# A change to a kernel

A Trainium2 kernel in Tile. Each change is traced through the code before it is run; then its result is given, and at the end why.

## The inputs

From the reference program:

~~~python
D_MODEL = 2048
BATCH = 1
SEQ = 256
DEPTH = 2
N_EVEN = (DEPTH + 1) // 2
N_ODD = DEPTH // 2
DN_ALPHA = (2.0 * DEPTH) ** 0.25
DN_BETA = (8.0 * DEPTH) ** -0.25
LN_EPS = 1e-5
CS_BLOCK = 128
POOL_WIDTH = D_MODEL // 2
POOL_WINDOWS = (2, 4, 8, 16)
POOL_GROUPS = len(POOL_WINDOWS)
POOL_GROUP_DIM = POOL_WIDTH // POOL_GROUPS
SB_HEADS = 8
SB_HEAD_DIM = (D_MODEL - POOL_WIDTH) // SB_HEADS
SB_WIDTH = SB_HEADS * SB_HEAD_DIM
SB_BLOCK = 128
EVEN_IN = POOL_WIDTH + 3 * SB_WIDTH
EVEN_MIX = POOL_WIDTH + SB_WIDTH
SGU_WIDTH = D_MODEL
SGU_GROUPS = 8
SGU_GROUP_DIM = SGU_WIDTH // SGU_GROUPS
SGU_CHUNK = 128
ODD_IN = 2 * SGU_WIDTH
FFN_DIM = 5632
N_EXPERTS = 8
TOP_K = 2
EXPERT_DIM = 1408
kernel_name = 'hybrid_pool_stickbreak_sgu_moe_deepnorm'
_first_inputs = setup_inputs
_narrow_inputs = setup_inputs
~~~

The reference program's inputs, by name, type and shape:

~~~text
x: float32 [1, 256, 2048]
even_w_in: float32 [1, 2048, 4096]
even_pool_w: float32 [1, 4, 256, 256]
even_pool_scale: float32 [1, 1024]
even_w_out: float32 [1, 2048, 2048]
even_ln1_g: float32 [1, 2048]
even_ln1_b: float32 [1, 2048]
even_ffn_w_gu: float32 [1, 2048, 11264]
even_ffn_w_down: float32 [1, 5632, 2048]
even_ln2_g: float32 [1, 2048]
even_ln2_b: float32 [1, 2048]
odd_w_in: float32 [1, 2048, 4096]
odd_sgu_ln_g: float32 [1, 2048]
odd_sgu_ln_b: float32 [1, 2048]
odd_sgu_w: float32 [1, 8, 128, 128]
odd_sgu_b: float32 [1, 8, 128]
odd_w_out: float32 [1, 2048, 2048]
odd_ln1_g: float32 [1, 2048]
odd_ln1_b: float32 [1, 2048]
odd_router: float32 [1, 2048, 8]
odd_moe_w_gu: float32 [1, 8, 2048, 2816]
odd_moe_w_down: float32 [1, 8, 1408, 2048]
odd_ln2_g: float32 [1, 2048]
odd_ln2_b: float32 [1, 2048]
~~~

## The kernel

This version passes the check below. Parts that the changes do not touch are left out, as marked.

~~~python
import math
from contextlib import ExitStack
import numpy as np
import concourse.bass as bass
import concourse.tile as tile
from concourse import mybir
F32 = mybir.dt.float32
F32R = mybir.dt.float32r
BF16 = mybir.dt.bfloat16
I32 = mybir.dt.int32
AF = mybir.ActivationFunctionType
ALU = mybir.AluOpType
AX = mybir.AxisListType
P = 128
D = 2048
KC = D // P
NT = 2
CB = 512
NCB = D // CB
WINDOWS = (2, 4, 8, 16)
NEXP = 8
FF_BLOCKS = 5632 // CB
EXP_W = (512, 512, 384)
EXP_KC = 1408 // P
ALPHA = 4.0 ** 0.25
# ... lines 26 to 40 stand in the diff
    i = np.arange(P)
    c[:, C_IDENT:C_IDENT + P] = np.eye(P)
    c[:, C_NSUF:C_NSUF + P] = np.where(i[:, None] >= i[None, :], -1.0, 0.0)
    c[:, C_NONE:C_NONE + P] = -1.0
    c[:, C_NEG:C_NEG + P] = np.where(i[:, None] >= i[None, :], -1e30, 0.0)
    c[:, C_LT:C_LT + P] = i[:, None] < i[None, :]
    c[:, C_ONE:C_ONE + P] = 1.0
    c[:, C_IOTA1:C_IOTA1 + P] = i[None, :] + 1
    c[:, C_IOTA8:C_IOTA8 + NEXP] = np.arange(NEXP)[None, :] - NEXP
    pos = np.arange(2 * P)
    for g, w in enumerate(WINDOWS):
        cnt = np.minimum(pos + 1, w).astype(np.float32)
        s, t = pos[:, None], pos[None, :]
        m = np.where((s <= t) & (s > t - w), np.float32(1.0) / cnt[None, :], np.float32(0.0))
        m = (m - np.eye(2 * P, dtype=np.float32)).astype(np.float32)
        o = C_BAND + g * 384
# ... lines 57 to 59 left out
class Trunk:
    def __init__(self, ctx, tc, i, out):
        self.ctx, self.tc, self.nc, self.i, self.out = ctx, tc, tc.nc, i, out
    def pool(self, name, bufs=1, side=None, space=None):
        kw = {} if space is None else {"space": space}
        return self.tc.tile_pool(name=name, bufs=bufs, side=side, **kw)
    def acc(self):
        return self.pacc.tile([P, CB], F32, tag="acc", name="acc")
    def ps(self):
# ... lines 69 to 98 stand in the diff
    def transpose4(self, src, n=4):
        ps = self.ps()
# ... lines 101 to 118 stand in the diff
    def rstd(self, stats):
        nc, s = self.nc, self.psm
        mv = s.tile([P, 2], F32, tag="mv", name="mv", bufs=4)
        nc.vector.bn_aggr(mv, stats)
        v = s.tile([P, 1], F32, tag="lnv", name="lnv", bufs=4)
        y = s.tile([P, 1], F32, tag="lny", name="lny", bufs=4)
        q = s.tile([P, 1], F32, tag="lnq", name="lnq", bufs=4)
        nc.vector.tensor_scalar(v, mv[:, 1:2], EPS, None, ALU.add)
        nc.vector.tensor_scalar(y.bitcast(I32), v.bitcast(I32), -0.5, RSQRT_MAGIC, ALU.mult, ALU.add)
        for _ in range(3):
            nc.vector.scalar_tensor_tensor(q, y, v, y, ALU.mult, ALU.mult)
# ... lines 130 to 135 stand in the diff
        v.scalar_tensor_tensor(x if out is None else out, x, rstd, B, ALU.mult, ALU.add)
    def add_stats(self, t, n, acc, stats, first):
        nc = self.nc
        hs = self.h[t][:, n * CB:(n + 1) * CB]
        if first:
            nc.vector.scalar_tensor_tensor(hs, hs, ALPHA, acc, ALU.mult, ALU.add)
        else:
# ... lines 143 to 160 stand in the diff
            xh, xl = xT[t, k // 8]
            return xh[:, k % 8, :], xl[:, k % 8, :]
        return lhs
# ... lines 164 to 196 stand in the diff
                    for t in range(NT):
                        v[t] = self.unit("v", F32, [P, 1024])
                if 2 <= n < 6:
# ... lines 200 to 207 stand in the diff
                        tok = pa.tile([P, CB], F32, tag="tok", name="tok", bufs=2)
                        nc.scalar.mul(tok, acc, 1.0 / math.sqrt(P) if n % 2 == 0 else 1.0)
                        ps = self.transpose4(tok).rearrange("p (c t) -> p c t", c=4)
                        nc.vector.tensor_copy(qk[n][:, :, t * P:(t + 1) * P], ps)
                    else:
                        p = pa.tile([P, CB], F32, tag="p", name="p", bufs=3)
                        nc.scalar.copy(p, acc)
# ... lines 215 to 219 left out
        def mlhs(k, t):
# ... lines 221 to 223 left out
    def attention(self, half, qT, kT, v):
        nc, pa = self.nc, self.pa
        if self.mixA is None:
            self.mixA = {t: (self.unit("mAh"), self.unit("mAl")) for t in range(NT)}
        W = 3 * P
        for hl in range(4):
            head = half * 4 + hl
            Z = self.ps()
            mm = nc.tensor.matmul
            mm(Z[:, 0:256], kT[:, hl, 0:P], qT[:, hl, :], start=True, stop=False, skip_group_check=True)
            mm(Z[:, 256:W], kT[:, hl, P:], qT[:, hl, P:], start=False, stop=False, skip_group_check=True)
            mm(Z[:, 0:P], self.identb, self.negm, start=False, stop=False, skip_group_check=True)
            mm(Z[:, 256:W], self.identb, self.negm, start=False, stop=False, skip_group_check=True)
            L = pa.tile([P, W], F32, tag="attL", name="attL", bufs=2)
            nc.scalar.activation(L, Z[:, :W], AF.Abs)
# ... lines 239 to 246 stand in the diff
            hs = slice(head * P, (head + 1) * P)
            mm(O[:, 0:256], v[0][:, hs], a[:, 0:256], start=True, stop=False, skip_group_check=True)
            mm(O[:, P:256], v[1][:, hs], a[:, 256:W], start=False, stop=True, skip_group_check=True)
            for t in range(NT):
                hi, lo = self.mixA[t]
                self.split_evac(O[:, t * P:(t + 1) * P], hi[:, head, :], lo[:, head, :])
    def pool_mixer(self, n, t):
        nc, pa = self.nc, self.pa
        mm = nc.tensor.matmul
        if self.mixP is None:
            self.mixP = {}
        if t not in self.mixP:
            self.mixP[t] = (self.unit("mPh"), self.unit("mPl"))
        hi, lo = self.mixP[t]
        for gl in range(2):
            g = n * 2 + gl
            bo = g * 384
            ps = self.ps()
            for c in range(2):
                cs = slice(gl * 256 + c * P, gl * 256 + (c + 1) * P)
# ... lines 267 to 269 left out
                else:
                    mm(o, self.p[0][:, cs], self.band[:, bo + P:bo + 256], start=c == 0, stop=False,
                       skip_group_check=True)
                    mm(o, self.p[1][:, cs], self.band[:, bo + 256:bo + 384], start=False, stop=True,
                       skip_group_check=True)
# ... lines 275 to 277 left out
            for d in range(2):
                for c in range(2):
                    mm(y[:, d * P:(d + 1) * P], self.poolw[:, g, c, d * P:(d + 1) * P], dT[:, c, :],
                       start=d == 0 and c == 0, stop=c == 1, skip_group_check=True)
            for d in range(2):
# ... lines 283 to 286 left out
                nc.vector.scalar_tensor_tensor(lo[:, ch, :], ys, sc, hi[:, ch, :].bitcast(F32),
                                               ALU.mult, ALU.subtract)
    def out_proj(self, w, lhs, g, b):
        stats = [self.stats_tile() for _ in range(NT)]
        for n in range(NCB):
            groups = [(*self.load_split(w[n, kg], 4, CB), 4) for kg in range(4)]
            if n == NCB - 1:
                G, B = self.load_gb(g, b)
            for t in range(NT):
# ... lines 296 to 302 stand in the diff
        with self.pool("ffn", side="right") as pf:
            def gate_up(j):
                accs = {}
                hT = {}
                for u in range(2):
                    groups = [(*self.load_split(i["even_ffn_gu"][j, u, kg], 4, CB), 4) for kg in range(4)]
                    for t in range(NT):
                        accs[u, t] = self.block(groups, lhs, t)
                        if u == 1:
                            hT[t] = self.swiglu(pf, accs[0, t], accs[1, t], CB, 4, "f")
                return hT
            def down(j, hT, last):
                groups = [(*self.load_split(i["even_ffn_down"][j, n], 4, CB), 4) for n in range(NCB)]
                order = [(t, n) for t in range(NT) for n in range(NCB)] if last else \
                        [(t, n) for n in range(NCB) for t in range(NT)]
                G = B = None
                if last:
                    G, B = self.load_gb(i["even_ln2_g"], i["even_ln2_b"])
                for t, n in order:
                    acc = self.block([groups[n]], lambda k, t: (hT[t][0][:, k, :], hT[t][1][:, k, :]), t)
                    self.add_stats(t, n, acc, stats[t] if last else None, j == 0)
                return G, B
# ... lines 325 to 330 stand in the diff
            G, B = down(FF_BLOCKS - 1, prev, True)
# ... lines 332 to 338 stand in the diff
        hi = pf.tile([P, 4, P], F32R, tag="hTh", name="hTh", bufs=4)
        lo = pf.tile([P, 4, P], F32R, tag="hTl", name="hTl", bufs=4)
# ... lines 341 to 347 stand in the diff
        with self.pool("sgu", side="right") as pg:
            wT = pg.tile([P, 8, P], F32, tag="sguw", name="sguw", bufs=1)
            bB = pg.tile([P, 8, P], F32, tag="sgub", name="sgub", bufs=1)
            v = {(t, hf): pg.tile([P, 1024], F32, tag="sguv", name="sguv", bufs=4)
                 for t in range(NT) for hf in range(2)}
            mT = {}
            stats = [self.stats_tile() for _ in range(NT)]
            G = B = None
            for n in range(8):
                groups = [(*self.load_split(i["odd_w_in"][n, kg], 4, CB), 4) for kg in range(4)]
                if n == 1:
                    nc.sync.dma_start(wT, i["odd_sgu_w"].rearrange("p (g t) -> p g t", g=8))
# ... lines 360 to 365 stand in the diff
                    acc = self.block(groups, lhs, t)
                    if n < 4:
                        vs = v[t, n // 2][:, (n % 2) * CB:(n % 2 + 1) * CB]
                        nc.scalar.activation(vs, acc, AF.Gelu_apprx_tanh)
                        nc.vector.bn_stats(stats[t][:, n, :], vs)
                        if n == 3:
                            mean, rstd = self.rstd(stats[t])
                            for q in range(4):
                                vs = v[t, q // 2][:, (q % 2) * CB:(q % 2 + 1) * CB]
                                self.ln_apply(vs, mean, rstd, G[q], B[q])
                                ps = self.ps()
                                for j in range(4):
                                    c = q * 4 + j
                                    nc.tensor.matmul(ps[:, j * P:(j + 1) * P],
                                                     v[t, q // 2][:, (c % 8) * P:(c % 8 + 1) * P],
                                                     wT[:, c // 2, :], start=True, stop=True)
                                if q % 2 == 0:
                                    mT[t, q // 2] = self.unit("mT", F32)
                                nc.vector.tensor_tensor(
                                    mT[t, q // 2][:, (q % 2) * 4:(q % 2) * 4 + 4, :].rearrange(
                                        "p (g c) t -> p g c t", c=2),
                                    ps.rearrange("p (g c t) -> p g c t", g=2, c=2),
                                    bB[:, q * 2:q * 2 + 2, :].unsqueeze(2).to_broadcast([P, 2, 2, P]),
                                    ALU.add)
                    else:
                        q = n - 4
# ... lines 392 to 398 stand in the diff
                            mix[t, q // 2] = (self.unit("mxh"), self.unit("mxl"))
                        hi, lo = mix[t, q // 2]
                        self.split_evac(m, hi[:, cs, :], lo[:, cs, :])
        return self.lhs_of(mix)
    def moe(self, stats, G, B):
        nc, tc, i = self.nc, self.tc, self.i
        with self.pool("moe", side="right") as pm:
            self.pm = pm
            router = pm.tile([P, KC, NEXP], F32, tag="router", name="router", bufs=1)
            nc.sync.dma_start(router, i["odd_router"].rearrange("p (k e) -> p k e", k=KC))
# ... lines 409 to 438 stand in the diff
                if t == 1:
                    mm(pp[:, :NEXP], self.c[:, C_ONE:C_ONE + P], sel[0], start=False, stop=True)
                pos1[t] = pm.tile([P, NEXP], F32, tag="pos1", name="pos1", bufs=2)
                nc.vector.scalar_tensor_tensor(pos1[t], pp[:, :NEXP], 1.0, sel[t], ALU.add, ALU.mult)
            cnt = self.ps()
            mm(cnt[:, :NEXP], self.c[:, C_ONE:C_ONE + P], sel[0], start=True, stop=False)
            mm(cnt[:, :NEXP], self.c[:, C_ONE:C_ONE + P], sel[1], start=False, stop=True)
# ... lines 446 to 492 stand in the diff
        def small(tag, w=NEXP):
            return s.tile([P, w], F32, tag=tag, name=tag, bufs=2)
        logits = small("logits")
        vec.tensor_copy(logits, lg[:, :NEXP])
        m8 = small("m8")
        vec.max(m8, logits)
        eq = small("eq")
        i8 = self.c[:, C_IOTA8:C_IOTA8 + NEXP]
        idx = small("idx", 1)
        ohs = []
        for r in range(2):
            if r == 0:
                vec.tensor_scalar(eq, logits, m8[:, 0:1], None, ALU.is_equal)
# ... lines 506 to 510 left out
            vec.tensor_scalar(oh, i8, idx, None, ALU.is_equal)
            ohs.append(oh)
# ... lines 513 to 515 left out
        vec.tensor_tensor(ex, m8[:, 1:2], m8[:, 0:1], ALU.subtract)
        nc.scalar.activation(ex, ex, AF.Exp)
        vec.tensor_scalar(w1, ex, 1.0, None, ALU.add)
        vec.reciprocal(w1, w1)
        vec.tensor_tensor(w2, ex, w1, ALU.mult)
        sel = small("sel")
        gates = small("gates")
        vec.tensor_tensor(sel, ohs[0], ohs[1], ALU.add)
# ... lines 524 to 570 stand in the diff
            for u in range(2):
                groups = []
                for kg in range(4):
                    if b < 2:
                        src = i["odd_moe_gu"][e, b * 2 + u, kg]
                    else:
                        src = i["odd_moe_gu2"][e, u, kg]
                    groups.append((*self.load_split(src, 4, w), 4))
# ... lines 579 to 587 stand in the diff
            groups = []
            for kg, kc in enumerate((4, 4, 3)):
                src = i["odd_moe_down"][e, n][:, kg * 4 * CB:kg * 4 * CB + kc * CB]
# ... lines 591 to 597 stand in the diff
                ps = self.ps()
# ... lines 599 to 620 stand in the diff
        for t in range(NT):
            nc.sync.dma_start(self.h[t], i["x"][t * P:(t + 1) * P, :])
# ... lines 623 to 634 stand in the diff
    with ExitStack() as ctx:
        Trunk(ctx, tc, i, out).build()
def pack_cols(w, cols, kgroups, width):
    kc = w.shape[0] // (P * kgroups)
    v = np.stack([w[:, c:c + width] for c in cols])
    v = v.reshape(len(cols), kgroups, kc, P, width)
    return np.ascontiguousarray(v.transpose(0, 1, 3, 2, 4)).reshape(len(cols), kgroups, P, kc * width)
def layouts(x, even_w_in, even_pool_w, even_pool_scale, even_w_out, even_ln1_g, even_ln1_b,
            even_ffn_w_gu, even_ffn_w_down, even_ln2_g, even_ln2_b,
            odd_w_in, odd_sgu_ln_g, odd_sgu_ln_b, odd_sgu_w, odd_sgu_b, odd_w_out,
            odd_ln1_g, odd_ln1_b, odd_router, odd_moe_w_gu, odd_moe_w_down,
            odd_ln2_g, odd_ln2_b):
    a = {}
    x2 = np.ascontiguousarray(x[0])
# ... lines 649 to 653 left out
    a["even_w_in"] = pack_cols(even_w_in[0], cols, 4, CB)
    a["even_pool_w"] = np.ascontiguousarray(
        even_pool_w[0].reshape(4, 2, P, 256).transpose(2, 0, 1, 3)).reshape(P, 4 * 2 * 256)
    a["even_pool_scale"] = np.ascontiguousarray(even_pool_scale[0].reshape(8, P).T)
    wo = pack_cols(even_w_out[0], range(0, D, CB), 4, CB)
    a["even_w_out"] = np.ascontiguousarray(wo[:, [2, 3, 0, 1]])
    for n, v in (("even_ln1_g", even_ln1_g), ("even_ln1_b", even_ln1_b), ("even_ln2_g", even_ln2_g),
                 ("even_ln2_b", even_ln2_b), ("odd_ln1_g", odd_ln1_g), ("odd_ln1_b", odd_ln1_b),
                 ("odd_ln2_g", odd_ln2_g), ("odd_ln2_b", odd_ln2_b),
                 ("odd_sgu_ln_g", odd_sgu_ln_g), ("odd_sgu_ln_b", odd_sgu_ln_b)):
        a[n] = np.ascontiguousarray(v[0])
    ff = FF_BLOCKS * CB
    cols = [c for j in range(FF_BLOCKS) for c in (j * CB, ff + j * CB)]
    a["even_ffn_gu"] = pack_cols(even_ffn_w_gu[0], cols, 4, CB).reshape(FF_BLOCKS, 2, 4, P, 4 * CB)
# ... lines 668 to 673 stand in the diff
    a["odd_router"] = np.ascontiguousarray(
        odd_router[0].reshape(KC, P, NEXP).transpose(1, 0, 2)).reshape(P, KC * NEXP)
    ed = EXP_KC * P
    gu = odd_moe_w_gu[0]
    a["odd_moe_gu"] = np.stack([pack_cols(gu[x], [0, ed, CB, ed + CB], 4, CB) for x in range(NEXP)])
    a["odd_moe_gu2"] = np.stack([pack_cols(gu[x], [2 * CB, ed + 2 * CB], 4, EXP_W[2]) for x in range(NEXP)])
    wd = odd_moe_w_down[0].reshape(NEXP, EXP_KC, P, NCB, CB)
    a["odd_moe_down"] = np.ascontiguousarray(wd.transpose(0, 3, 2, 1, 4)).reshape(NEXP, NCB, P, EXP_KC * CB)
    return a
def build_nc(shapes):
# ... lines 684 to 686 left out
    out = nc.dram_tensor("out_0_dram", (NT * P, D), F32, kind="ExternalOutput").ap()
# ... lines 688 to 696 left out
~~~

## The check

Each version is built for the chip and then run in the instruction-level simulator with its race detector on. The run must end, and the outputs must be finite and agree with the reference within bounds. A version can fail by a data race, a semaphore race, a deadlock, NaN or inf, wrong values, a read of memory that it has not written, or a refusal by the build. The simulator fills memory that was never written with NaN and refuses most reads of bytes that still belong to an earlier tile. Tile gives a tile its slot at its first write; tiles of one tag take their slots in the order in which the code first writes them, while other ready work may be reordered; a deadlock over slots is found when the kernel is built. The race detector takes semaphore waits and drains, with what follows from them, as order. Queue order serves between TensorE's matmuls and transposes, except in the row-tile case below; on another engine it does not order a compute instruction's write after an earlier compute instruction's read, whatever the distance. It also counts as data races, when nothing orders them, two engines on one PSUM bank and 32-partition quadrant, reads included; two matmuls from different row tiles of one tiling mode into one bank and quadrant; and two Pool instructions in which different Q7 cores both read or both write the same 16 partitions, the cores being counted from each operand's start partition. A wait on an engine's compute instruction covers its earlier compute instructions. Most reads of SBUF or PSUM bytes last written under another tensor's name are refused, padding included.

## Change 1, to the kernel above

~~~diff
--- before.py
+++ after.py
@@ -26,15 +26,15 @@
 EPS = 1e-5
 RSQRT_MAGIC = float(0x5F3759DF)
 C_IDENT = 0
-C_NSUF = 128
-C_NONE = 256
-C_NEG = 384
-C_LT = 512
-C_ONE = 640
-C_IOTA1 = 768
-C_IOTA8 = 896
-C_MAIN = 904
-C_BAND = C_MAIN
+C_LT = 128
+C_ONE = 256
+C_IOTA1 = 384
+C_IOTA8 = 512
+C_MAIN = 520
+C_NSUF = C_MAIN
+C_NONE = C_NSUF + 128
+C_NEG = C_NONE + 128
+C_BAND = C_NEG + 128
 C_ALL = C_BAND + 4 * 384
 def make_consts():
     c = np.zeros((P, C_ALL), np.float32)
@@ -69,30 +69,38 @@
         return self.pps.tile([P, CB], F32, tag="ps", name="ps")
     def unit(self, name, dt=F32R, shape=None):
         return self.punit.tile(shape or [P, 8, P], dt, tag="unit", name=name)
-    def load_split(self, src, kc, w):
+    def load_split(self, src, kc, w, parts=1):
         nc = self.nc
         raw = self.praw.tile([P, kc, w], F32, tag="raw", name="raw")
-        nc.sync.dma_start(raw, src.rearrange("p (k n) -> p k n", k=kc))
         wh = self.pw.tile([P, kc, w], F32R, tag="wh", name="wh")
         wl = self.pw.tile([P, kc, w], F32R, tag="wl", name="wl")
-        nc.scalar.copy(wh, raw)
-        nc.vector.tensor_tensor(wl, raw, wh.bitcast(F32), ALU.subtract)
+        src = src.rearrange("p (k n) -> p k n", k=kc)
+        step = kc // parts
+        for q in range(0, kc, step):
+            qs = slice(q, q + step)
+            nc.sync.dma_start(raw[:, qs, :], src[:, qs, :])
+            nc.scalar.copy(wh[:, qs, :], raw[:, qs, :])
+            nc.vector.tensor_tensor(wl[:, qs, :], raw[:, qs, :], wh[:, qs, :].bitcast(F32), ALU.subtract)
         return wh, wl
     def mm3(self, acc, xh, xl, wh, wl, first, last):
         mm = self.nc.tensor.matmul
         mm(acc, xh, wh, start=first, stop=False)
         mm(acc, xh, wl, start=False, stop=False)
         mm(acc, xl, wh, start=False, stop=last)
+    def blocks(self, groups, lhs, tiles, w=CB):
+        accs = {t: self.acc() for t in tiles}
+        n = sum(g[2] for g in groups)
+        k0 = 0
+        for wh, wl, kc in groups:
+            for t in tiles:
+                for j in range(kc):
+                    k = k0 + j
+                    xh, xl = lhs(k, t)
+                    self.mm3(accs[t][:, :w], xh, xl, wh[:, j, :], wl[:, j, :], k == 0, k == n - 1)
+            k0 += kc
+        return accs
     def block(self, groups, lhs, t, w=CB):
-        acc = self.acc()
-        n = sum(g[2] for g in groups)
-        k = 0
-        for wh, wl, kc in groups:
-            for j in range(kc):
-                xh, xl = lhs(k, t)
-                self.mm3(acc[:, :w], xh, xl, wh[:, j, :], wl[:, j, :], k == 0, k == n - 1)
-                k += 1
-        return acc
+        return self.blocks(groups, lhs, [t], w)[t]
     def split_evac(self, src, hi, lo):
         self.nc.scalar.copy(hi, src)
         self.nc.vector.tensor_tensor(lo, src, hi.bitcast(F32), ALU.subtract)
@@ -101,18 +109,12 @@
         for j in range(n):
             self.nc.tensor.transpose(ps[:, j * P:(j + 1) * P], src[:, j * P:(j + 1) * P], self.ident)
         return ps
-    def load_gb(self, g, b, units=False):
+    def load_gb(self, g, b):
         res = []
         for v in (g, b):
-            if units:
-                ts = [self.unit("gb", F32, [P, D // 2]) for _ in range(2)]
-                for k, u in enumerate(ts):
-                    self.nc.sync.dma_start(u, v[k * (D // 2):(k + 1) * (D // 2)].partition_broadcast(P))
-                res.append([ts[n // 2][:, (n % 2) * CB:(n % 2 + 1) * CB] for n in range(NCB)])
-            else:
-                r = self.praw.tile([P, D], F32, tag="raw", name="gb")
-                self.nc.sync.dma_start(r, v.partition_broadcast(P))
-                res.append([r[:, n * CB:(n + 1) * CB] for n in range(NCB)])
+            r = self.praw.tile([P, D], F32, tag="raw", name="gb")
+            self.nc.sync.dma_start(r, v.partition_broadcast(P))
+            res.append([r[:, n * CB:(n + 1) * CB] for n in range(NCB)])
         return res
     def stats_tile(self):
         return self.psm.tile([P, NCB, 6], F32, tag="stats", name="stats", bufs=4)
@@ -130,6 +132,10 @@
             nc.vector.tensor_scalar(q, q, -0.5, 1.5, ALU.mult, ALU.add)
             nc.vector.tensor_tensor(y, y, q, ALU.mult)
         return mv[:, 0:1], y
+    def nmr(self, mean, rstd):
+        r = self.psm.tile([P, 1], F32, tag="nmr", name="nmr", bufs=4)
+        self.nc.vector.scalar_tensor_tensor(r, mean, -1.0, rstd, ALU.mult, ALU.mult)
+        return r
     def ln_apply(self, x, mean, rstd, G, B, out=None):
         v = self.nc.vector
         v.scalar_tensor_tensor(x, x, mean, G, ALU.subtract, ALU.mult)
@@ -143,18 +149,32 @@
             nc.vector.tensor_tensor(hs, hs, acc, ALU.add)
         if stats is not None:
             nc.vector.bn_stats(stats[:, n, :], hs)
-    def ln_to_lhs(self, t, stats, G, B, xT):
+    def ln_to_lhs(self, t, stats, which, xT):
+        nc = self.nc
         mean, rstd = self.rstd(stats)
+        gc, bc = self.lncols[:, 2 * which, :], self.lncols[:, 2 * which + 1, :]
         for half in range(2):
             xh = self.unit("xh")
             xl = self.unit("xl")
             for q in range(2):
                 n = half * 2 + q
                 hs = self.h[t][:, n * CB:(n + 1) * CB]
-                self.ln_apply(hs, mean, rstd, G[n], B[n])
+                nc.vector.tensor_scalar(hs, hs, mean, rstd, ALU.subtract, ALU.mult)
                 ps = self.transpose4(hs).rearrange("p (c t) -> p c t", c=4)
-                self.split_evac(ps, xh[:, q * 4:q * 4 + 4, :], xl[:, q * 4:q * 4 + 4, :])
+                f = self.pln.tile([P, 4, P], F32, tag="lnT", name="lnT")
+                for j in range(4):
+                    c = n * 4 + j
+                    nc.scalar.activation(f[:, j, :], ps[:, j, :], AF.Identity, bias=bc[:, c:c + 1],
+                                         scale=gc[:, c:c + 1])
+                self.split_evac(f, xh[:, q * 4:q * 4 + 4, :], xl[:, q * 4:q * 4 + 4, :])
             xT[t, half] = (xh, xl)
+    def finish_h(self, G, B):
+        v = self.nc.vector
+        for t in range(NT):
+            for n in range(NCB):
+                hs = self.h[t][:, n * CB:(n + 1) * CB]
+                v.tensor_tensor(hs, hs, G[n], ALU.mult)
+                v.tensor_tensor(hs, hs, B[n], ALU.add)
     @staticmethod
     def lhs_of(xT):
         def lhs(k, t):
@@ -164,33 +184,44 @@
     def even_mixer(self):
         nc, i = self.nc, self.i
         xT = {}
-        for t in range(NT):
-            for half in range(2):
-                xh, xl = self.unit("x0h"), self.unit("x0l")
-                raw = self.praw.tile([P, 8, P], F32, tag="raw", name="xraw")
-                nc.sync.dma_start(raw, i["xT"][t, half].rearrange("p (k n) -> p k n", k=8))
-                self.split_evac(raw, xh, xl)
-                xT[t, half] = (xh, xl)
+        first = []
+        def load_x(t, half):
+            xh, xl = self.unit("x0h"), self.unit("x0l")
+            raw = self.praw.tile([P, 8, P], F32, tag="raw", name="xraw")
+            nc.sync.dma_start(raw, i["xT"][t, half].rearrange("p (k n) -> p k n", k=8))
+            for q in range(2):
+                qs = slice(q * 4, q * 4 + 4)
+                self.split_evac(raw[:, qs, :], xh[:, qs, :], xl[:, qs, :])
+            xT[t, half] = (xh, xl)
+        for kg in range(4):
+            if kg % 2 == 0:
+                load_x(0, kg // 2)
+            first.append((*self.load_split(i["even_w_in"][0, kg], 4, CB, parts=2 if kg == 0 else 1), 4))
+            if kg % 2 == 0:
+                load_x(1, kg // 2)
+        self.load_consts()
         lhs = self.lhs_of(xT)
         with self.pool("att", side="right") as pa:
             self.pa = pa
-            self.band = pa.tile([P, 4 * 384], F32, tag="band", name="band", bufs=1)
+            self.ca = pa.tile([P, C_ALL - C_MAIN], F32, tag="ca", name="ca", bufs=1)
+            self.band = self.ca[:, C_BAND - C_MAIN:]
+            self.nsuf = self.ca[:, 0:P]
+            self.none = self.ca[:, P:2 * P]
             self.poolw = pa.tile([P, 4, 2, 256], F32, tag="poolw", name="poolw", bufs=1)
             self.pscale = pa.tile([P, 8], F32, tag="pscale", name="pscale", bufs=1)
             self.negm = pa.tile([P, P], BF16, tag="negm", name="negm", bufs=1)
             self.identb = pa.tile([P, P], BF16, tag="identb", name="identb", bufs=1)
-            nc.vector.tensor_copy(self.negm, self.c[:, C_NEG:C_NEG + P])
-            nc.vector.tensor_copy(self.identb, self.ident)
             self.mixA = None
             self.mixP = None
             v = {}
             qk = {}
             for n in range(8):
-                groups = []
-                for kg in range(4):
-                    groups.append((*self.load_split(i["even_w_in"][n, kg], 4, CB), 4))
+                groups = first if n == 0 else [
+                    (*self.load_split(i["even_w_in"][n, kg], 4, CB), 4) for kg in range(4)]
                 if n == 2:
-                    nc.sync.dma_start(self.band, i["consts"][:, C_BAND:C_ALL])
+                    nc.sync.dma_start(self.ca, i["consts"][:, C_MAIN:C_ALL])
+                    nc.vector.tensor_copy(self.negm, self.ca[:, 2 * P:3 * P])
+                    nc.vector.tensor_copy(self.identb, self.ident)
                     nc.sync.dma_start(self.poolw, i["even_pool_w"].rearrange("p (g c d) -> p g c d", g=4, c=2))
                     nc.sync.dma_start(self.pscale, i["even_pool_scale"])
                 if n == 0:
@@ -200,8 +231,9 @@
                     qk[n] = self.unit("qkT", F32, [P, 4, 2 * P])
                 if n == 6:
                     self.p = {}
+                both = self.blocks(groups, lhs, range(NT)) if n == 0 else None
                 for t in range(NT):
-                    acc = self.block(groups, lhs, t)
+                    acc = both[t] if n == 0 else self.block(groups, lhs, t)
                     if n < 2:
                         nc.scalar.copy(v[t][:, n * CB:(n + 1) * CB], acc)
                     elif n < 6:
@@ -239,8 +271,8 @@
             nc.scalar.activation(L, L, AF.Exp, scale=-1.0)
             nc.scalar.activation(L, L, AF.Ln, bias=1.0)
             nc.vector.scalar_tensor_tensor(L, Z[:, :W], 0.0, L, ALU.max, ALU.add)
-            mm(Z[:, :W], self.c[:, C_NSUF:C_NSUF + P], L, start=False, stop=False, skip_group_check=True)
-            mm(Z[:, P:256], self.c[:, C_NONE:C_NONE + P], L[:, 256:W], start=False, stop=True, skip_group_check=True)
+            mm(Z[:, :W], self.nsuf, L, start=False, stop=False, skip_group_check=True)
+            mm(Z[:, P:256], self.none, L[:, 256:W], start=False, stop=True, skip_group_check=True)
             a = pa.tile([P, W], F32, tag="atta", name="atta", bufs=2)
             nc.scalar.activation(a, Z[:, :W], AF.Exp)
             O = self.ps()
@@ -296,7 +328,7 @@
                 acc = self.block(groups, lhs, t)
                 self.add_stats(t, n, acc, stats[t], True)
         return stats, G, B
-    def ffn(self, xT):
+    def ffn(self, xT, G, B):
         nc, i = self.nc, self.i
         lhs = self.lhs_of(xT)
         stats = [self.stats_tile() for _ in range(NT)]
@@ -325,6 +357,8 @@
             prev = None
             for j in range(FF_BLOCKS):
                 hT = gate_up(j)
+                if j == 0:
+                    self.finish_h(G, B)
                 if prev is not None:
                     down(j - 1, prev, False)
                 prev = hT
@@ -332,7 +366,7 @@
         return stats, G, B
     def swiglu(self, pf, gate, up, w, nch, tag):
         nc = self.nc
-        s = pf.tile([P, CB], F32, tag="silu", name="silu", bufs=2)
+        s = self.pln.tile([P, CB], F32, tag="lnT", name="silu")
         nc.scalar.activation(s[:, :w], gate[:, :w], AF.Silu)
         nc.vector.tensor_tensor(s[:, :w], s[:, :w], up[:, :w], ALU.mult)
         ps = self.transpose4(s, nch)
@@ -341,7 +375,7 @@
         pv = ps[:, :w].rearrange("p (c t) -> p c t", c=nch)
         self.split_evac(pv, hi[:, :nch, :], lo[:, :nch, :])
         return hi, lo
-    def sgu(self, xT):
+    def sgu(self, xT, G0, B0):
         nc, i = self.nc, self.i
         lhs = self.lhs_of(xT)
         mix = {}
@@ -360,6 +394,8 @@
                     nc.sync.dma_start(bB.rearrange("p g t -> p (g t)"), i["odd_sgu_b"].partition_broadcast(P))
                     nc.gpsimd.affine_select(wT, wT, pattern=[[0, 8], [1, P]], compare_op=ALU.is_ge, fill=0.0,
                                             base=0, channel_multiplier=-1)
+                if n == 1:
+                    self.finish_h(G0, B0)
                 if n == 3:
                     G, B = self.load_gb(i["odd_sgu_ln_g"], i["odd_sgu_ln_b"])
                 for t in range(NT):
@@ -392,7 +428,7 @@
                         u = pg.tile([P, CB], F32, tag="sguu", name="sguu", bufs=2)
                         nc.scalar.activation(u, acc, AF.Gelu_apprx_tanh)
                         ps = self.transpose4(u).rearrange("p (c t) -> p c t", c=4)
-                        m = pg.tile([P, 4, P], F32, tag="sgum", name="sgum", bufs=2)
+                        m = self.pln.tile([P, 4, P], F32, tag="lnT", name="sgum")
                         cs = slice((q % 2) * 4, (q % 2) * 4 + 4)
                         nc.vector.tensor_tensor(m, ps, mT[t, q // 2][:, cs, :], ALU.mult)
                         if q % 2 == 0:
@@ -409,30 +445,39 @@
             xtok = {}
             sel, pos1, gg = {}, {}, {}
             for t in range(NT):
+                gg[t] = pm.tile([P, 2 * P], F32R, tag="gg", name="gg", bufs=2)
+                nc.vector.tensor_copy(gg[t][:, :P], self.ident)
+                nc.gpsimd.memset(gg[t][:, P:].bitcast(F32), 0.0)
+            for t in range(NT):
                 mean, rstd = self.rstd(stats[t])
+                nmr = self.nmr(mean, rstd) if t else None
                 lg = self.acc()
                 for half in range(2):
                     xtok[t, half] = (self.unit("xth", shape=[P, 1024]), self.unit("xtl", shape=[P, 1024]))
                 for n in range(NCB):
                     hs = self.h[t][:, n * CB:(n + 1) * CB]
-                    self.ln_apply(hs, mean, rstd, G[n], B[n])
+                    if t:
+                        nc.scalar.activation(hs, hs, AF.Identity, bias=nmr, scale=rstd)
+                        nc.vector.tensor_tensor(hs, hs, G[n], ALU.mult)
+                        nc.vector.tensor_tensor(hs, hs, B[n], ALU.add)
+                    else:
+                        self.ln_apply(hs, mean, rstd, G[n], B[n])
                     ps = self.transpose4(hs)
-                    rT = pm.tile([P, CB], F32, tag="silu", name="rT", bufs=2)
+                    rT = self.pln.tile([P, CB], F32, tag="lnT", name="rT")
                     nc.scalar.copy(rT, ps)
                     for j in range(4):
                         k = n * 4 + j
                         nc.tensor.matmul(lg[:, :NEXP], rT[:, j * P:(j + 1) * P], router[:, k, :],
                                          start=k == 0, stop=k == KC - 1)
-                for n in range(NCB):
-                    hs = self.h[t][:, n * CB:(n + 1) * CB]
                     xh, xl = xtok[t, n // 2]
                     cs = slice((n % 2) * CB, (n % 2 + 1) * CB)
-                    self.split_evac(hs, xh[:, cs], xl[:, cs])
+                    nc.scalar.copy(xh[:, cs], hs)
+                    eng = nc.gpsimd if t and n < 3 else nc.vector
+                    eng.tensor_tensor(xl[:, cs], hs, xh[:, cs].bitcast(F32), ALU.subtract)
                 sel[t], gates = self.top2(lg)
-                gt = pm.tile([P, NEXP, 2], F32R, tag="gg", name="gg", bufs=2)
-                nc.scalar.copy(gt[:, :, 0], gates)
-                nc.vector.tensor_tensor(gt[:, :, 1], gates, gt[:, :, 0].bitcast(F32), ALU.subtract)
-                gg[t] = gt
+                gv = gg[t][:, P:P + 2 * NEXP].rearrange("p (e s) -> p e s", s=2)
+                nc.scalar.copy(gv[:, :, 0], gates)
+                nc.vector.tensor_tensor(gv[:, :, 1], gates, gv[:, :, 0].bitcast(F32), ALU.subtract)
                 pp = self.ps()
                 mm = nc.tensor.matmul
                 mm(pp[:, :NEXP], self.c[:, C_LT:C_LT + P], sel[t], start=True, stop=t == 0)
@@ -446,47 +491,48 @@
             most = pm.tile([P, 1], I32, tag="most", name="most", bufs=1)
             nc.vector.tensor_reduce(most, cnt[:, :NEXP], AX.X, ALU.max)
             fstats = [self.stats_tile() for _ in range(NT)]
-            gat = None
+            gat = self.gather(xtok, [pos1[t][:, 0:2] for t in range(NT)], gg, 0, 0)
             for e in range(NEXP):
-                if gat is None:
-                    gat = self.gather(xtok, [pos1[t][:, e:e + 1] for t in range(NT)],
-                                      [gg[t][:, e, :] for t in range(NT)], 0)
-                hT = self.expert_up(e, gat)
-                nxt = None
-                if e + 1 < NEXP:
-                    nxt = self.gather(xtok, [pos1[t][:, e + 1:e + 2] for t in range(NT)],
-                                      [gg[t][:, e + 1, :] for t in range(NT)], 0)
-                if e == NEXP - 1:
-                    G, B = self.load_gb(i["odd_ln2_g"], i["odd_ln2_b"], units=True)
-                self.expert_down(e, gat, hT, e == 0, fstats if e == NEXP - 1 else None)
-                gat = nxt
+                cur = gat
+                hT = self.expert_up(e, cur, e % 2)
+                if e % 2 and e + 1 < NEXP:
+                    gat = self.gather(xtok, [pos1[t][:, e + 1:e + 3] for t in range(NT)], gg, e + 1, 0)
+                self.expert_down(e, cur, e % 2, hT, e == 0, fstats if e == NEXP - 1 else None)
             most_v = nc.values_load(most[0:1, 0:1], min_val=0, max_val=2 * P)
             with tc.If(most_v > P):
                 pr = pm.tile([P, NT, NEXP], F32, tag="pr", name="pr", bufs=1)
-                gr = pm.tile([P, NT, NEXP, 2], F32R, tag="gr", name="gr", bufs=1)
                 for t in range(NT):
                     nc.vector.tensor_copy(pr[:, t, :], pos1[t])
-                    nc.vector.tensor_copy(gr[:, t, :, :], gg[t].bitcast(F32))
-                with tc.For_i(0, NEXP, 1) as e:
-                    gat = self.gather(xtok, [pr[:, t, 0:1] for t in range(NT)],
-                                      [gr[:, t, 0, :] for t in range(NT)], P)
-                    hT = self.expert_up(e, gat)
-                    self.expert_down(e, gat, hT, False, None)
-                    pr2 = pm.tile([P, NT, NEXP], F32, tag="pr2", name="pr2", bufs=1)
-                    gr2 = pm.tile([P, NT, NEXP, 2], F32, tag="gr2", name="gr2", bufs=1)
-                    nc.vector.tensor_copy(pr2, pr)
-                    nc.vector.tensor_copy(gr2, gr.bitcast(F32))
-                    nc.vector.tensor_copy(pr[:, :, 0:NEXP - 1], pr2[:, :, 1:NEXP])
-                    nc.vector.tensor_copy(gr[:, :, 0:NEXP - 1, :], gr2[:, :, 1:NEXP, :])
+                with tc.For_i(0, NEXP, 2) as e:
+                    gat = self.gather(xtok, [pr[:, t, 0:2] for t in range(NT)], gg, 0, P)
+                    for p in range(2):
+                        hT = self.expert_up(e + p, gat, p)
+                        self.expert_down(e + p, gat, p, hT, False, None)
+                    sh = pm.tile([P, NT, 3 * NEXP], F32, tag="sh", name="sh", bufs=1)
+                    for t in range(NT):
+                        gv = gg[t][:, P:P + 2 * NEXP]
+                        nc.vector.tensor_copy(sh[:, t, :NEXP], pr[:, t, :])
+                        nc.vector.tensor_copy(sh[:, t, NEXP:], gv.bitcast(F32))
+                        nc.vector.tensor_copy(pr[:, t, 0:NEXP - 2], sh[:, t, 2:NEXP])
+                        nc.vector.tensor_copy(gv[:, 0:2 * NEXP - 4], sh[:, t, NEXP + 4:3 * NEXP])
                 for t in range(NT):
                     for n in range(NCB):
                         nc.vector.bn_stats(fstats[t][:, n, :], self.h[t][:, n * CB:(n + 1) * CB])
+            G, B = self.load_gb(i["odd_ln2_g"], i["odd_ln2_b"])
+            k = 0
             for t in range(NT):
                 mean, rstd = self.rstd(fstats[t])
+                nmr = self.nmr(mean, rstd)
                 for n in range(NCB):
                     hs = self.h[t][:, n * CB:(n + 1) * CB]
-                    self.ln_apply(hs, mean, rstd, G[n], B[n])
+                    if k % 3 == 2:
+                        self.ln_apply(hs, mean, rstd, G[n], B[n])
+                    else:
+                        nc.scalar.activation(hs, hs, AF.Identity, bias=nmr, scale=rstd)
+                        nc.vector.tensor_tensor(hs, hs, G[n], ALU.mult)
+                        nc.gpsimd.tensor_tensor(hs, hs, B[n], ALU.add)
                     nc.sync.dma_start(self.out[t * P:(t + 1) * P, n * CB:(n + 1) * CB], hs)
+                    k += 1
     def top2(self, lg):
         nc, s = self.nc, self.pm
         vec = nc.vector
@@ -524,47 +570,54 @@
         vec.tensor_scalar(gates, ohs[0], w1, None, ALU.mult)
         vec.scalar_tensor_tensor(gates, ohs[1], w2, gates, ALU.mult, ALU.add)
         return sel, gates
-    def gather(self, xtok, pos, gates, offset):
+    def gather(self, xtok, pos, gg, e, offset):
         nc, pm = self.nc, self.pm
         mm = nc.tensor.matmul
         Dt = []
         for t in range(NT):
-            d = pm.tile([P, P], F32R, tag="Dt", name="Dt", bufs=4)
-            if offset:
-                nc.vector.tensor_scalar(d, self.iota1, float(offset), pos[t], ALU.add, ALU.is_equal)
-            else:
-                nc.vector.tensor_scalar(d, self.iota1, pos[t], None, ALU.is_equal)
+            d = pm.tile([P, 2, P], F32R, tag="Dt", name="Dt", bufs=2)
+            for p in range(2):
+                if offset:
+                    nc.vector.tensor_scalar(d[:, p, :], self.iota1, float(offset), pos[t][:, p:p + 1],
+                                            ALU.add, ALU.is_equal)
+                else:
+                    nc.vector.tensor_scalar(d[:, p, :], self.iota1, pos[t][:, p:p + 1], None, ALU.is_equal)
             Dt.append(d)
-        ps = self.ps()
-        mm(ps[:, 0:P], Dt[0], self.identr, start=True, stop=True, skip_group_check=True)
-        mm(ps[:, P:256], Dt[1], self.identr, start=False, stop=True, skip_group_check=True)
-        for t in range(NT):
-            mm(ps[:, 256:258], Dt[t], gates[t], start=False, stop=t == 1, skip_group_check=True)
-        DT = pm.tile([P, NT, P], F32R, tag="DT", name="DT", bufs=2)
-        nc.scalar.copy(DT, ps[:, 0:256].rearrange("p (a b) -> p a b", a=2))
-        gs2 = pm.tile([P, 2], F32, tag="gs2", name="gs2", bufs=2)
-        gs = pm.tile([P, 1], F32, tag="gs", name="gs", bufs=2)
-        nc.vector.tensor_copy(gs2, ps[:, 256:258])
-        nc.vector.tensor_tensor(gs, gs2[:, 0:1], gs2[:, 1:2], ALU.add)
         xe = {}
-        for half in range(2):
+        for q in range(4):
             for part in range(2):
-                u = self.unit("xe")
-                for q in range(2):
+                u = self.unit("xe", shape=[P, 4, 2 * P])
+                for r in range(2):
                     ps = self.ps()
-                    for j in range(4):
-                        o = ps[:, j * P:(j + 1) * P]
-                        cs = slice((q * 4 + j) * P, (q * 4 + j + 1) * P)
+                    for j in range(2):
+                        o = ps[:, j * 256:(j + 1) * 256]
+                        c = q * 4 + r * 2 + j
+                        cs = slice((c % 8) * P, (c % 8 + 1) * P)
                         for t in range(NT):
-                            mm(o, xtok[t, half][part][:, cs], Dt[t], start=t == 0, stop=t == 1)
-                    nc.scalar.copy(u[:, q * 4:q * 4 + 4, :], ps.rearrange("p (c t) -> p c t", c=4))
-                xe[half, part] = u
-        return xe, DT, gs
-    def expert_up(self, e, gat):
+                            mm(o, xtok[t, c // 8][part][:, cs], Dt[t].rearrange("p a b -> p (a b)"),
+                               start=j == 0 and t == 0, stop=t == 1, skip_group_check=True)
+                    nc.scalar.copy(u[:, r * 2:r * 2 + 2, :], ps.rearrange("p (c t) -> p c t", c=2))
+                xe[q, part] = u
+        DTs, gss = [], []
+        for p in range(2):
+            ps = self.ps()
+            for t in range(NT):
+                mm(ps[:, t * 256:(t + 1) * 256], Dt[t][:, p, :], gg[t], start=t == 0, stop=True,
+                   skip_group_check=True)
+            DT = pm.tile([P, NT, P], F32R, tag="DT", name="DT", bufs=3)
+            pv = ps.rearrange("p (a b) -> p a b", a=2)
+            nc.scalar.copy(DT, pv[:, :, 0:P])
+            gs = pm.tile([P, 1], F32, tag="gs", name="gs", bufs=4)
+            nc.vector.tensor_reduce(gs, pv[:, :, P + 2 * (e + p):P + 2 * (e + p) + 2], AX.XY, ALU.add)
+            DTs.append(DT)
+            gss.append(gs)
+        return xe, DTs, gss
+    def expert_up(self, e, gat, p):
         i, pm = self.i, self.pm
         xe = gat[0]
         def lhs(k, t):
-            return xe[k // 8, 0][:, k % 8, :], xe[k // 8, 1][:, k % 8, :]
+            ts = slice(p * P, (p + 1) * P)
+            return xe[k // 4, 0][:, k % 4, ts], xe[k // 4, 1][:, k % 4, ts]
         hT = []
         for b, w in enumerate(EXP_W):
             accs = []
@@ -579,9 +632,9 @@
                 accs.append(self.block(groups, lhs, 0, w))
             hT.append(self.swiglu(pm, accs[0], accs[1], w, w // P, "m"))
         return hT
-    def expert_down(self, e, gat, hT, first, stats):
+    def expert_down(self, e, gat, p, hT, first, stats):
         nc, i, pm = self.nc, self.i, self.pm
-        _, DT, gs = gat
+        DT, gs = gat[1][p], gat[2][p]
         def lhs(k, t):
             return hT[k // 4][0][:, k % 4, :], hT[k // 4][1][:, k % 4, :]
         for n in range(NCB):
@@ -591,7 +644,7 @@
                 groups.append((*self.load_split(src, kc, CB), kc))
             acc = self.block(groups, lhs, 0)
             yh = pm.tile([P, CB], F32R, tag="yh", name="yh", bufs=2)
-            yl = pm.tile([P, CB], F32R, tag="yl", name="yl", bufs=2)
+            yl = pm.tile([P, CB], F32R, tag="yl", name="yl", bufs=1)
             nc.scalar.mul(yh, acc, gs)
             nc.vector.scalar_tensor_tensor(yl, acc, gs, yh.bitcast(F32), ALU.mult, ALU.subtract)
             for t in range(NT):
@@ -599,22 +652,26 @@
                 nc.tensor.matmul(ps, DT[:, t, :], yh, start=True, stop=False)
                 nc.tensor.matmul(ps, DT[:, t, :], yl, start=False, stop=True)
                 self.add_stats(t, n, ps, None if stats is None else stats[t], first)
+    def load_consts(self):
+        nc, i = self.nc, self.i
+        nc.sync.dma_start(self.c, i["consts"][:, 0:C_MAIN])
+        nc.sync.dma_start(self.lncols, i["ln_cols"].rearrange("p (a c) -> p a c", a=4))
     def build(self):
         nc, ctx, i = self.nc, self.ctx, self.i
         e = ctx.enter_context
         pc = e(self.pool("const"))
         self.psm = e(self.pool("small"))
+        self.pln = e(self.pool("ln", 2))
         self.praw = e(self.pool("raw", 4))
         self.pw = e(self.pool("w", 4))
         self.punit = e(self.pool("units", 18))
         self.pacc = e(self.pool("acc", 4, space=bass.MemoryType.PSUM))
         self.pps = e(self.pool("ps", 4, space=bass.MemoryType.PSUM))
         self.c = pc.tile([P, C_MAIN], F32, tag="c", name="c")
-        self.identr = pc.tile([P, P], F32R, tag="identr", name="identr")
-        nc.sync.dma_start(self.c, i["consts"][:, 0:C_MAIN])
+        self.lncols = pc.tile([P, 4, KC], F32, tag="lncols", name="lncols")
         self.ident = self.c[:, C_IDENT:C_IDENT + P]
         self.iota1 = self.c[:, C_IOTA1:C_IOTA1 + P]
-        nc.vector.tensor_copy(self.identr, self.ident)
+        nc.scalar.preload_act_table_set("natural_log_exp_and_others")
         mlhs = self.even_mixer()
         ph = e(self.pool("h", side="right"))
         self.h = [ph.tile([P, D], F32, tag=f"h{t}", name=f"h{t}") for t in range(NT)]
@@ -623,12 +680,12 @@
         stats, G, B = self.out_proj(i["even_w_out"], mlhs, i["even_ln1_g"], i["even_ln1_b"])
         xT = {}
         for t in range(NT):
-            self.ln_to_lhs(t, stats[t], G, B, xT)
-        stats, G, B = self.ffn(xT)
+            self.ln_to_lhs(t, stats[t], 0, xT)
+        stats, G, B = self.ffn(xT, G, B)
         xT = {}
         for t in range(NT):
-            self.ln_to_lhs(t, stats[t], G, B, xT)
-        mlhs = self.sgu(xT)
+            self.ln_to_lhs(t, stats[t], 1, xT)
+        mlhs = self.sgu(xT, G, B)
         stats, G, B = self.out_proj(i["odd_w_out"], mlhs, i["odd_ln1_g"], i["odd_ln1_b"])
         self.moe(stats, G, B)
 def trunk_kernel(tc, i, out):
@@ -668,6 +725,8 @@
     wd = even_ffn_w_down[0].reshape(FF_BLOCKS, 4, P, NCB, CB)
     a["even_ffn_down"] = np.ascontiguousarray(wd.transpose(0, 3, 2, 1, 4)).reshape(FF_BLOCKS, NCB, P, 4 * CB)
     a["odd_w_in"] = pack_cols(odd_w_in[0], [2048, 2560, 3072, 3584, 0, 512, 1024, 1536], 4, CB)
+    a["ln_cols"] = np.ascontiguousarray(np.stack(
+        [v[0].reshape(KC, P).T for v in (even_ln1_g, even_ln1_b, even_ln2_g, even_ln2_b)], axis=1)).reshape(P, 4 * KC)
     a["odd_sgu_w"] = np.ascontiguousarray(odd_sgu_w[0].transpose(2, 0, 1)).reshape(P, 8 * P)
     a["odd_sgu_b"] = np.ascontiguousarray(odd_sgu_b[0].reshape(8 * P))
     a["odd_w_out"] = pack_cols(odd_w_out[0], range(0, D, CB), 4, CB)
~~~

### Trace

1. Hunks in order:
- Constants are re-laid: `C_MAIN = 520`, with NSUF, NONE, NEG and band behind it.
- `load_split` gains `parts`; `blocks` interleaves accumulators of tag `acc`.
- `load_gb` loses `units`; `nmr` is new.
- `ln_to_lhs` uses `lncols` and tag `lnT` of `pln`; `finish_h` is new.
- `even_mixer` interleaves the x and weight loads; `ca` replaces `band`.
- Attention uses `self.nsuf` and `self.none`.
- `ffn` and `sgu` take G, B; `silu`, `sgum` and `rT` move to `lnT`.
- `moe`: `gg` becomes [P,256], gathers serve two experts, the loop steps by 2, and the tail uses three engines.
- `gather`, `expert_up` and `expert_down` take the pair index; `yl` has one slot.
- `build` drops `identr` and adds `lncols` and an activation table preload; `layouts` adds `ln_cols`.

2. Constants. LT, ONE, IOTA1 and IOTA8 end at 520 and lie in `self.c`. `ca` spans 384 + 1536 = 1920 columns. `nsuf` is 0:128, `none` 128:256, and `negm` copies 256:384, which is C_NEG - C_MAIN = 256. `band` starts at 384. `make_consts` uses the same names. `ca` is loaded at n == 2, before both the `negm` copy and attention. `ident` is loaded by `load_consts`, ahead of its first reader.

3. `load_split` with parts=2: step 2, slices 0:2 and 2:4, so all of raw, wh and wl is written. For kc=3, parts=1, step is 3 and one slice covers it.

4. `blocks`: for each group both t run, and `k = k0 + j` goes 0..15. start falls at k == 0, stop at k == 15. Could the interleaved groups clear each other's bits? `first_mm` clears a bank's `has_written` bits, says the Trainium skill's PSUM page, but the two `acc` tiles sit in different banks. `block` returns element t of a one-tile dict, so its result is unchanged.

5. First loads. Raw tiles are written in the order x, w0, x, w1, x, w2, x, w3, and each is freed by its two evacuations. The wh/wl slots take four groups, exactly 4. Units: 8 for x0, then 2 for v. No tile waits on a later one.

6. `ln_to_lhs`. `ln_cols` stacks `reshape(KC, P).T` on axis 1, so element [p, a, c] is value c*128+p. After the transpose, partition p of chunk `c = n*4 + j` is that feature. Rows 0,1 and 2,3 match `which`. ScalarE computes scale*x + bias with [P,1] operands, reads PSUM and writes SBUF, which is legal. h remains without gain until `finish_h`. Does a residual add see it too early? In `ffn`, `finish_h` is called at j == 0, and `down(0)` first runs at j == 1. In `sgu` it runs at n == 1 and the add is in the later `out_proj`. The in-place multiply follows the transposes in program order, so Tile adds the WAR wait.

7. Raw slots with G and B held: 2 of 4 remain for the four `load_split` calls of u=0 and u=1, each freed by its own evacuation. In `sgu`, G0 and B0 die at n == 1, before `load_gb` at n == 3. No cycle forms.

8. Tag `lnT`, 2 slots: `f`, `s`, `m` and `rT` are each written, consumed and dropped before the second successor. All are 2048 bytes, and none is kept for a later phase.

9. Space in moe, bytes per partition.
- Before: const 3616+512; raw 32768; w 65536; units 73728; h 16384; router 512; hTh and hTl 16384; silu 4096; gg 128; Dt 2048; DT 2048; yh and yl 8192; gr, pr, pr2, gr2, gs2, gs 512.
- After: const 2080+256; `ln` 4096; nmr 128; gg 2048; Dt 2048; DT 3072; yh and yl 6144; pr, sh, gs 384; no silu.
- Changed items before: 4128+4096+128+2048+2048+8192+512 = 21152. After: 2336+4096+128+2048+2048+3072+6144+384 = 20256.
The moe peak shrinks by 896 bytes. sgu drops sgum's 4096 and gains 4096+128, less 1792 of const. The attention phase grows by 1536+2432, but it has no h beside it and stays well under the moe peak in the printed tiles; a few pool_mixer tiles are left out.

10. `gg`: 0:128 is ident, the rest is memset 0 by Pool in SBUF, then gates land in 128:144. All 256 columns are written before a matmul. The memset goes through a float32 view while the matmul reads F32R; would the builder object? Zero is exact, and the Trainium skill does not say that such a view is refused. That stays open.

11. `gather` data. c = q*4 + r*2 + j covers 0..15, and `xtok[t, c // 8]` at (c % 8)*128 is right. Bank columns are 0:256 and 256:512. start only at j=0, t=0 clears the bits, so j=1, t=0 overwrites and t=1 adds. `u` receives chunks r*2 and r*2+1, and `expert_up` reads k//4, k%4 with token slice p. These agree.

12. `gather` gates. The matmul Dt[t][:, p].T @ gg[t] gives slot-by-token in 0:128 and gates behind it. The second t writes columns 256:512 with cleared bits, so it overwrites. The XY reduce covers 2 x 2 values, hi and lo for both t: the full gate. Maximum column is 128+16. VectorE reads one PSUM input. `Dt` with `is_equal` matches old behaviour, and offset P is kept.

13. Slots. Pairs: e=0 uses gather(0); at e=1 gather(2) runs after `expert_up`. Units: 8 xtok + 8 xe = 16 of 18; the new xe takes 2 free slots and then those freed by `expert_up(1)`. DT: expert 1's is live plus two new, 3 of 3. gs: 1 + 2 of 4. Dt: the older pair is already spent. At e=7 no gather is made. `yl` with one slot waits only on the two projections of the previous n.

14. Overflow loop: e = 0, 2, 4, 6. `pr` shifts by 2 through `sh[:, t, 2:8]`. Gates shift by 4 from `sh` 12:24, which is old gate elements 4..15, twelve into twelve. Gather reads e=0, columns 0..3. Experts e and e+1 match. `i[...][e + p]` is a runtime index plus one; the true maximum is 7, though how the builder bounds it is unseen.

15. moe and tail LN: nmr = -mean*rstd, so x*rstd + nmr is the normalised value, then times G, plus B. Pool takes SBUF operands only, all from partition 0, so each core keeps its own 16 partitions. G and B now come through raw after the If. Statistics are recomputed inside the If, behind its loop, for changed h.

16. Removed names: `identr`, `units=True`, and every C_NSUF/C_NONE/C_NEG read of `self.c` in the printed lines are gone. `preload_act_table_set` is a new builder call and alters only which tables are loaded.

17. Weighing: no order, slot or index fault appears. The riskiest new access is the shared bank in `gather`, closed by `start=j == 0 and t == 0`. The remaining risk is a builder refusal over the F32 memset view or the `e + p` bound. The forecast is that it passes.

Verdict before the run: it passes the check (chance of passing: 77 in 100).

### Result

The version passed the check.

## Why change 1 passed

A near version deadlocked:

~~~text
DeadlockException: Deadlock detected!
Tile raw_15254 (needed by I-15114, BassTileConditionalBlock from kernel.py::510) is waiting for a slot of tag 'raw' (without tag= or offset=, a tile's tag is its name) of pool 'raw' (bufs=4); only 2 of that tag's slots are held (by gb_14832, gb_14834), but this control-flow block can't start until as many are free as its body uses.
If the tiles on a line above must be live at the same time, raise bufs= for their tag or give some of them another tag.
  line 760, in kernel: nc = build_nc({n: v.shape for n, v in a.items()})
  line 754, in build_nc: with tile.TileContext(nc) as tc:
~~~

From that version to this one:

~~~diff
--- before.py
+++ after.py
@@ -110,16 +110,10 @@
             self.nc.tensor.transpose(ps[:, j * P:(j + 1) * P], src[:, j * P:(j + 1) * P], self.ident)
         return ps
-    def load_gb(self, g, b, units=False):
+    def load_gb(self, g, b):
         res = []
         for v in (g, b):
-            if units:
-                ts = [self.unit("gb", F32, [P, D // 2]) for _ in range(2)]
-                for k, u in enumerate(ts):
-                    self.nc.sync.dma_start(u, v[k * (D // 2):(k + 1) * (D // 2)].partition_broadcast(P))
-                res.append([ts[n // 2][:, (n % 2) * CB:(n % 2 + 1) * CB] for n in range(NCB)])
-            else:
-                r = self.praw.tile([P, D], F32, tag="raw", name="gb")
-                self.nc.sync.dma_start(r, v.partition_broadcast(P))
-                res.append([r[:, n * CB:(n + 1) * CB] for n in range(NCB)])
+            r = self.praw.tile([P, D], F32, tag="raw", name="gb")
+            self.nc.sync.dma_start(r, v.partition_broadcast(P))
+            res.append([r[:, n * CB:(n + 1) * CB] for n in range(NCB)])
         return res
     def stats_tile(self):
@@ -504,6 +498,4 @@
                 if e % 2 and e + 1 < NEXP:
                     gat = self.gather(xtok, [pos1[t][:, e + 1:e + 3] for t in range(NT)], gg, e + 1, 0)
-                if e == NEXP - 1:
-                    G, B = self.load_gb(i["odd_ln2_g"], i["odd_ln2_b"])
                 self.expert_down(e, cur, e % 2, hT, e == 0, fstats if e == NEXP - 1 else None)
             most_v = nc.values_load(most[0:1, 0:1], min_val=0, max_val=2 * P)
@@ -527,4 +519,5 @@
                     for n in range(NCB):
                         nc.vector.bn_stats(fstats[t][:, n, :], self.h[t][:, n * CB:(n + 1) * CB])
+            G, B = self.load_gb(i["odd_ln2_g"], i["odd_ln2_b"])
             k = 0
             for t in range(NT):
~~~

The place where this version could most easily break is the hold on `raw` slots around the overflow block. That pool has `bufs=4`, and the body of `tc.If(most_v > P)` calls `expert_up` and `expert_down`, whose `load_split` calls take `raw` tiles. The message states the rule: the control-flow block can't start until as many slots are free as its body uses.

In the near version, `G, B = self.load_gb(i["odd_ln2_g"], i["odd_ln2_b"])` ran at `e == NEXP - 1`, before the block. Both tiles, `gb_14832` and `gb_14834`, are read only by the final normalisation after the block, so they held two slots across it. Two remained, and the body's need was not met. The blocked instruction is the `BassTileConditionalBlock`, and the build stopped there.

Here the same line stands after the `tc.If` body, directly before `k = 0`, so neither tile has a slot when the block starts. The kernel before the change also loaded early, but with `units=True`, which put the four half tiles under tag `unit` and left `raw` free. The change removes that path, so the late position of the call now carries the protection.

On a chip. No chip run of this version is shown, and a pass in the simulator leaves that open.

The trace in hindsight. The forecast was right. Step 15 comes nearest to the deciding point, "G and B now come through raw after the If", but draws no slot consequence. Step 7 checks held G and B only in `ffn` and `sgu`, and no step states the block's entry rule. One count in step 7 is loose: `gate_up` calls `load_split` four times for each `u`, eight times in all, not four for both; its conclusion stands, since each raw tile is freed by its own evacuation. The sums of step 9 hold: 21152 less 20256 is 896. The pass settles the doubts of step 10 (memset view) and steps 14 and 17 (`e + p` bound). Step 9 rested partly on left-out pool_mixer tiles.

To carry over. When a change moves tiles into a pool whose tag a Tile control-flow block also uses, check which tiles of that tag are live across the block, and compare the slots left with what the body uses.
